# A change to a kernel

A Trainium2 kernel in raw Bass. Each change is traced through the code before it is run; then its result is given, and at the end why.

## The inputs

From the reference program:

~~~python
D_MODEL = 2048
BATCH = 1
SEQ = 256
DEPTH = 2
CHUNK = 64
N_A = DEPTH // 2
N_B = DEPTH - N_A
CONV_WIDTH = 31
SB_HEADS = 16
SB_HEAD_DIM = D_MODEL // SB_HEADS
Q_BLOCK = 128
PEER_HEADS = 8
N_KEYS = 128
N_EXPERTS = N_KEYS * N_KEYS
PEER_TOPK = 16
D_QUERY = 256
D_QHALF = D_QUERY // 2
TOKEN_BLOCK = 128
ALPHA = (2.0 * DEPTH) ** 0.25
DEEPNORM_BETA = (8.0 * DEPTH) ** -0.25
LN_EPS = 1e-5
kernel_name = "yoco_conformer_stickbreaking_peer"
_drawn_inputs = setup_inputs
def setup_inputs(seed: int = 0) -> dict:
    key = jax.random.key(seed)
    ks = jax.random.split(key, 20)
    D = D_MODEL
    f32 = jnp.float32
    nrm = lambda k, shape, scale: jax.random.normal(k, shape, f32) * scale
    return {
        "x": jax.random.normal(ks[0], (BATCH, SEQ, D), f32),
        "conv_w_in": nrm(ks[1], (N_A, D, 2 * D), D ** -0.5),
        "conv_b_in": nrm(ks[2], (N_A, 2 * D), 0.02),
        "conv_w_dw": nrm(ks[3], (N_A, CONV_WIDTH, 1, D), CONV_WIDTH ** -0.5),
        "conv_b_dw": nrm(ks[4], (N_A, D), 0.02),
        "conv_ln_g": 1.0 + nrm(ks[5], (N_A, D), 0.02),
        "conv_ln_b": nrm(ks[6], (N_A, D), 0.02),
        "conv_w_out": nrm(ks[7], (N_A, D, D), D ** -0.5 * DEEPNORM_BETA),
        "conv_b_out": nrm(ks[8], (N_A, D), 0.02),
        "attn_w_kv": jnp.concatenate([
            nrm(ks[9], (D, D), D ** -0.5),
            nrm(ks[10], (D, D), D ** -0.5 * DEEPNORM_BETA)], axis=1),
        "attn_w_q": nrm(ks[11], (N_B, D, D), D ** -0.5),
        "attn_w_o": nrm(ks[12], (N_B, D, D), D ** -0.5 * DEEPNORM_BETA),
        "peer_w_q": nrm(ks[13], (DEPTH, D, PEER_HEADS * D_QUERY), D ** -0.5),
        "peer_sub_keys": nrm(ks[14], (DEPTH, PEER_HEADS, 2, N_KEYS, D_QHALF), D_QHALF ** -0.5),
        "peer_u": nrm(ks[15], (DEPTH, N_EXPERTS, D), D ** -0.5),
        "peer_v": nrm(ks[16], (DEPTH, N_EXPERTS, D), DEEPNORM_BETA),
        "ln_g": 1.0 + nrm(ks[17], (DEPTH, 2, D), 0.02),
        "ln_b": nrm(ks[18], (DEPTH, 2, D), 0.02),
    }
def setup_inputs(seed=0):
    import zlib
    import numpy as np
    out = dict(_drawn_inputs(seed))
    spreads = {}
    factors = {}
    for name, (base, spread) in spreads.items():
        noise = np.random.default_rng([zlib.crc32(name.encode()), seed]).standard_normal(out[name].shape)
        drawn = base * np.exp(spread * noise) if base else spread * noise
        out[name] = __import__('jax').numpy.asarray(drawn.astype(out[name].dtype))
    for name, factor in factors.items():
        out[name] = (out[name] * factor).astype(out[name].dtype)
    return out
~~~

## The kernel

This version passes the check below. Parts that the changes do not touch are left out, as marked.

~~~python
from contextlib import ExitStack
import concourse.bass as bass
from concourse import mybir
F32 = mybir.dt.float32
F32R = mybir.dt.float32r
U32 = mybir.dt.uint32
ALU = mybir.AluOpType
ACT = mybir.ActivationFunctionType
AX_X = mybir.AxisListType.X
P = 128
LN_EPS = 1e-5
TOPK = 16
RING = 4
U_RING = 8
TURNED = (3, 7)
# ... lines 16 to 22 stand in the diff
PART_LOGITS = 1
PART_INDEX = 15
PART_STEPS = 18
PILOT = 4
# ... lines 27 to 29 left out
def build(nc, x, conv_w_in, conv_b_in, conv_w_dw, conv_b_dw, conv_ln_g, conv_ln_b, conv_w_out, conv_b_out,
          attn_w_kv, attn_w_q, attn_w_o, peer_w_q, peer_sub_keys, peer_u, peer_v, ln_g, ln_b, out):
    _, S, D = x.shape
    KC = D // P
    TB = S // P
# ... lines 35 to 37 left out
    LAYERS, PH, _, NKEY, DQ = peer_sub_keys.shape
    HC = PH * 2
    NEXP = peer_u.shape[1]
    SLOTS = PH * TOPK
    GROUPS = SLOTS // U_RING
    DOTTED = [s for s in range(U_RING) if s not in TURNED]
    NT, ND = len(TURNED), len(DOTTED)
# ... lines 45 to 50 stand in the diff
        return HEAD_STEPS * h + (PART_STEPS if h >= EARLY_HEADS else 0)
    def part_at(tb, half):
        n = 2 * tb + half
        return HEAD_STEPS * (PH if n else EARLY_HEADS) + PART_STEPS * n
    Q = D // 512
# ... lines 56 to 66 left out
    with ExitStack() as ctx:
        def sb(name, shape, dt=F32):
            return ctx.enter_context(nc.sbuf_tensor(name, shape, dt))
        def sem(name):
            return ctx.enter_context(nc.semaphore(name))
        ps = ctx.enter_context(nc.psum_tensor("ps", [P, 8, 512], F32))
# ... lines 73 to 75 left out
        x_chan_at = nc.sbuf_base
# ... lines 77 to 86 left out
        iota_f = sb("iota_f", [P, P])
        NB_IN = 2 * KC
# ... lines 89 to 95 left out
        index_v = sb("index_v", [P, TB, SLOTS], U32)
        gate = sb("gate", [P, TB, SLOTS])
        index_now = sb("index_now", [P, 2, U_RING], U32)
        index_add = sb("index_add", [P, 2, TB, G_RING // TB], U32)
        coef = sb("coef", [P, TB, SLOTS])
        logits = sb("logits", [P, PH, TOPK])
        row_j = sb("row_j", [P, 2, SLOTS], U32)
        row_f = sb("row_f", [P, 2, SLOTS])
        gsum = sb("gsum", [P, 2, PH])
        by_slot = sb("by_slot", [P, TB, 3, P])
        row_e = nc.alloc_sbuf_tensor_at("row_e", [P, TB, 2, SLOTS], F32, offset=vec_at)
        x_hi = nc.alloc_sbuf_tensor_at("x_hi", [P, KC, S], F32R, offset=x_chan_at)
        x_lo = nc.alloc_sbuf_tensor_at("x_lo", [P, KC, S], F32R, offset=work_at + 4 * 12288)
        conv_lo = nc.alloc_sbuf_tensor_at("conv_lo", [P, KC, S], F32R, offset=work_at + 4 * 4096)
        o_hi = nc.alloc_sbuf_tensor_at("o_hi", [P, KC, S], F32R, offset=work_at)
        o_lo = nc.alloc_sbuf_tensor_at("o_lo", [P, KC, S], F32R, offset=work_at + 4 * 8192)
        w_hi = nc.alloc_sbuf_tensor_at("w_hi", [P, 2, D], F32R, offset=ring_at + 4 * 2 * 2 * D)
        w_lo = nc.alloc_sbuf_tensor_at("w_lo", [P, 2, D], F32R, offset=ring_at + 4 * 3 * 2 * D)
        mix = [nc.alloc_sbuf_tensor_at("mix0", [P, NKEY, P], F32, offset=work_at),
# ... lines 115 to 120 stand in the diff
        all_v = nc.alloc_sbuf_tensor_at("all_v", [P, D_RING, HALF], F32, offset=ln_rows_at)
        def view(at, *shape):
            n = 1
            for d in shape:
                n *= d
            v = work[:, at:at + n]
# ... lines 127 to 174 left out
        g_row = [sem(f"g_row{i}") for i in range(G_RING)]
# ... lines 176 to 203 left out
        dot_x_turned, dot_x_taken = sem("dot_x_turned"), sem("dot_x_taken")
        u_turned, u_taken = sem("u_turned"), sem("u_taken")
        h_steps, h_taken = sem("h_steps"), sem("h_taken")
        g_used, d_used = sem("g_used"), sem("d_used")
# ... lines 208 to 213 stand in the diff
        v_taken = sem("v_taken")
        z_ready, rest_ready, o_ready = sem("z_ready"), sem("rest_ready"), sem("o_ready")
        z_abs, z_soft, z_logit, att_masked = sem("z_abs"), sem("z_soft"), sem("z_logit"), sem("att_masked")
        z_copied, z_log, att_exp, o_copied = sem("z_copied"), sem("z_log"), sem("att_exp"), sem("o_copied")
        u_tab = peer_u.rearrange("l e d -> (l e) d")
        v_tab = peer_v.rearrange("l e (c d) -> (l e c) d", c=2)
# ... lines 220 to 241 left out
        def add_tile(k):
            if k < 4:
                return work[:, 16384 + k * HALF:16384 + (k + 1) * HALF]
            return more_add[:, k - 4, :]
# ... lines 246 to 249 left out
        def mix_bank(tb, b):
            return 2 * tb + b
# ... lines 252 to 262 left out
        def _(sp):
# ... lines 264 to 278 left out
            for i, w in enumerate((conv_b_dw, conv_ln_g, conv_ln_b)):
                at = NB_IN + i * KC
                sp.dma_start(vec_raw[at:at + KC, :], w.rearrange("l (r p) -> (l r) p", p=P)).then_inc(vec_loaded, 16)
            taps_by_row = conv_w_dw.rearrange("l w o (c p) -> (l w o c) p", p=P)
            RT = W * KC // 4
# ... lines 284 to 351 left out
        def _(pool):
# ... lines 353 to 357 left out
            pool.affine_select(ident[:, :], ones[:, :], pattern=[[-1, P]], base=0, channel_multiplier=1,
                               compare_op=ALU.is_equal, fill=0.0).then_inc(consts, 1)
# ... lines 360 to 363 left out
            pool.tensor_copy(iota_f[:, :], iota_i).then_inc(consts, 1)
            pool.wait_ge(consts, 8)
            pool.tensor_scalar(alpha_ident[:, :], ident[:, :], ALPHA, None, ALU.mult).then_inc(consts, 1)
            STEPS = 2 * W - 1
            pool.sem_inc(pool_free, 1)
# ... lines 369 to 371 left out
            def convolve(first, last):
                with pool.Fori(first, last) as i:
                    pool.wait_ge(glu_done, i * 4 + 5)
                    pool.sem_inc(pool_tick, 1)
                    pool.wait_ge(pool_fed, i * 2 + 2)
                    pool.sem_inc(pool_tick, 1)
                    pool.wait_ge(pool_steps, i * STEPS + STEPS)
                    pool.sem_inc(pool_tick, 1)
                    pool.tensor_scalar(pool_sum, pool_pad[:, 0:S], pool_tap[:, 0:1], pool_tap[:, W:W + 1],
                                       ALU.mult, ALU.add).then_inc(pool_steps, 1)
# ... lines 382 to 388 left out
                    pool.sem_inc(pool_tick, 1)
# ... lines 390 to 404 left out
            for layer in range(LAYERS):
# ... lines 406 to 408 left out
                for tb in range(TB):
                    if tb == 0:
                        pool.wait_ge(w_split, U_WQ[layer] + HALVES)
                    for part in range(2):
# ... lines 413 to 419 stand in the diff
                                    pool.tensor_copy(index_now[:, half, :],
                                                     index[:, tb, bass.ds(i * (2 * U_RING) + (part * (SLOTS // 2) + half * U_RING), U_RING)]) \
                                        .then_inc(index_copied, 1)
                                    pool.wait_ge(index_copied, i * 2 + (copied + half + 1))
                                    pool.sem_inc(pool_tick, 1)
                                    for s in range(U_RING):
                                        if opening and half == 0 and s == RING:
                                            pool.wait_ge(proj, 2 * (P_WQ[layer] + PANELS))
                                        if s in TURNED:
                                            pool.wait_ge(u_turned, i * (4 * NT) + ((base + half) * (2 * NT) + 2 * TURNED.index(s) + 2))
                                        else:
                                            pool.wait_ge(u_used, i * (2 * ND) + ((base + half) * ND + DOTTED.index(s) + 1))
                                        pool.sem_inc(pool_tick, 1)
                                        pool.indirect_dma_start(
                                            u_tile(s), None, u_tab,
                                            bass.IndirectOffsetOnAxis(ap=index_now[:, half, s:s + 1], axis=0)).then_inc(u_row[s], 16)
                        if tb == 0 and part == 0:
                            gather(0, 1, True)
                            gather(1, groups // 2, False)
# ... lines 439 to 445 stand in the diff
                    pool.sem_inc(pool_tick, 1)
# ... lines 447 to 458 stand in the diff
                rest = SLOTS // per * per
                gather_adds(0, slice(rest, SLOTS), SLOTS - rest, copied + SLOTS // per + 1, layer * TILES + TB * rest + 1)
        @block.tensor
        def _(pe):
# ... lines 463 to 468 stand in the diff
                        pe.wait_ge(x_loaded, 16 * TB)
                    for j in range(KC // 4):
                        if n:
                            pe.wait_ge(ln_steps[n - 1], LN_STEPS * tb + LN_HEAD + j + 1)
                        for c in range(4):
                            mm = pe.transpose(ps[:, Q * tb + j, c * P:(c + 1) * P],
                                              x_tok[:, tb, (4 * j + c) * P:(4 * j + c + 1) * P], ident[:, :])
                        mm.then_inc(xt_ready, 1)
# ... lines 477 to 479 left out
            def multiply_chan(u, j):
                for k in range(KC):
                    for t, (w, xx) in enumerate(passes(k, u, x_hi, x_lo, slice(0, P), slice(0, S))):
                        mm = pe.matmul(ps[:, j, 0:S], w, xx, start=(k == 0 and t == 0), stop=(k == KC - 1 and t == 2))
                mm.then_inc(proj, 1)
            def split_chan(u0, taken0):
                with pe.Fori(0, HALVES // 8) as i:
# ... lines 487 to 490 left out
            def split_tok(u0, hi, lo, ready, add):
                def multiply(k, tb):
                    for q in range(Q):
                        if k == KC - 1 and q:
                            mm.then_inc(bank_sum, 1)
                        for t, (w, xx) in enumerate(passes(k, u0 + k, hi, lo, None, slice(tb * P, (tb + 1) * P))):
                            mm = pe.matmul(ps[:, Q * tb + q, :], xx, w[:, q * 512:(q + 1) * 512],
# ... lines 498 to 500 left out
                for k in range(KC):
                    pe.wait_ge(w_split, u0 + k + 1)
                    ready(k)
                    mm = multiply(k, 0)
                    if k < KC - 2:
                        multiply(k, 1).then_inc(proj, 1)
                mm.then_inc(first_sum, 1)
# ... lines 508 to 518 left out
            RT = W * KC // 4
            for r in range(4):
                mm = pe.transpose(ps[:, 7, r * RT:(r + 1) * RT], taps_raw[0:RT, r, :], ident[0:RT, 0:RT])
            mm.then_inc(vec_t, 1)
            def hidden(first, last):
                with pe.Fori(first, last) as i:
                    for pair in range(2):
                        for m in range(2):
                            bank = 2 * pair + m
                            pe.wait_ge(glu_done, i * 4 + (bank + 1))
                            for kind in range(2):
# ... lines 530 to 532 left out
                                for k in range(KC):
                                    mm = pe.matmul(ps[:, bank, kind * S:(kind + 1) * S], panel_chan(s)[:, k, m * P:(m + 1) * P],
                                                   x_chan[:, k, :], start=(k == 0), stop=(k == KC - 1))
                                mm.then_inc(proj, 1)
# ... lines 537 to 540 left out
            for k in range(PILOT):
                mm = pe.matmul(ps[:, 7, 0:S], pilot_ones, conv[:, k, :], start=(k == 0), stop=(k == PILOT - 1))
            mm.then_inc(ch_stat, 1)
# ... lines 544 to 553 left out
            for n, k in enumerate(CONV_ORDER):
                wait_shifted(pe, k)
                mm = pe.matmul(ps[:, 7, 0:S], mean_ones, conv[:, k, :], start=(n == 0), stop=(n == KC - 1), skip_group_check=True)
                if n == KC - 1:
                    mm.then_inc(ch_stat, 1)
                pe.wait_ge(squared, n + 1)
                mm = pe.matmul(ps[:, 6, 0:S], mean_ones, squares[:, k, :], start=(n == 0), stop=(n == KC - 1), skip_group_check=True)
            mm.then_inc(ch_stat, 1)
# ... lines 562 to 566 left out
            def peer(layer):
                turn_x(1 + 2 * layer)
                pe.wait_ge(sk_loaded, 16 * (layer + 1))
                for j in range(HC // 4):
                    pe.wait_ge(x_split, 16 * layer + j + 1)
                    for c in range(4):
                        mm = pe.transpose(ps[:, j, c * P:(c + 1) * P], sk_raw[:, 4 * j + c, :], ident[:, :])
                    mm.then_inc(sk_ready, 1)
                pe.wait_ge(x_split, 16 * layer + 8)
                pe.wait_ge(sk_taken, 4 * (layer + 1))
                with pe.Fori(0, PANELS // RING) as i:
                    for s in range(RING):
# ... lines 579 to 583 left out
                        for m in range(2):
                            j = 2 * s + m
                            pe.wait_ge(chunk_taken, i * 8 + (8 + 48 * layer + j + 1))
                            for tb in range(TB):
                                mm = pe.matmul(ps[:, j, S + tb * P:S + (tb + 1) * P], q_now[:, j, tb * P:(tb + 1) * P],
                                               sk_t[:, bass.ds(i * 8 + j, 1), :].rearrange("p a b -> p (a b)"),
                                               start=True, stop=True)
                            mm.then_inc(score_ready, 1)
                pe.wait_ge(score_taken, 8 + HC * (layer + 1))
                def turn_slots(tb):
                    pe.wait_ge(route[layer], part_at(tb, 1) + PART_INDEX)
                    n = layer * TB + tb
                    pe.wait_ge(mix_taken, 2 + BATCHES * n)
                    for c in range(2):
# ... lines 598 to 611 stand in the diff
                            k = h * (KC // 2) + c
                            mm = pe.transpose(turned_banks(h)[:, c, :], x_tok[:, tb, k * P:(k + 1) * P], ident[:, :])
                        mm.then_inc(dot_x_turned, 1)
                    pe.wait_ge(dot_x_taken, 2 * (layer * TB + tb + 1))
                def turned_dots(tb, i):
                    base = (layer * TB + tb) * GROUPS
                    for e, s in enumerate(TURNED):
                        n = base * NT + e
                        pe.wait_ge(u_row[s], i * 16 + (base + 1) * 16)
                        for h in range(2):
                            pe.wait_ge(u_taken, i * (2 * NT) + (2 * n + h + 1))
                            for c in range(KC // 2):
                                k = h * (KC // 2) + c
                                mm = pe.transpose(turned_banks(h)[:, c, :], u_tile(s)[:, k * P:(k + 1) * P], ident[:, :])
                            mm.then_inc(u_turned, 1)
                        pe.wait_ge(h_taken, i * NT + (n + 1))
                        for h in range(2):
                            pe.wait_ge(u_taken, i * (2 * NT) + (2 * n + h + 3))
                            for c in range(KC // 2):
                                mm = pe.matmul(ps[:, 2 + e, 0:P], u_chan[:, h, c, :], x_dot[:, h * (KC // 2) + c, :],
                                               start=(h == 0 and c == 0), stop=(h == 1 and c == KC // 2 - 1), skip_group_check=True)
                            mm.then_inc(h_steps, 1)
                turn_dot_x(0)
                with pe.Fori(0, GROUPS) as i:
                    turned_dots(0, i)
                turn_dot_x(1)
                turned_dots(1, 0)
# ... lines 639 to 655 stand in the diff
                        residual(tb, q)
                def weigh(row, tile):
                    for tb in range(TB):
                        for q in range(Q // 2, Q):
                            mm = pe.matmul(ps[:, dense_bank(tb, q), :], mix[tb][:, row, :], tile[:, q * 512 - HALF:(q + 1) * 512 - HALF],
                                           start=False, stop=True, skip_group_check=True)
                    return mm
# ... lines 663 to 667 left out
                for k in range(D_RING):
                    pe.wait_ge(v_last[k % 2], (2 * layer + k // 2 + 1) * 16)
                    mm = weigh(full * D_RING + k, last_v[:, k % 2, :]).then_inc(d_used, 1)
# ... lines 671 to 722 left out
        def _(act):
# ... lines 724 to 746 left out
            def exp_of(layer, tb, half):
                act.wait_ge(route[layer], part_at(tb, half) + PART_LOGITS)
                part = logits[:, half * (PH // 2):(half + 1) * (PH // 2), :]
# ... lines 750 to 756 left out
            with act.Fori(0, KC // 4) as i:
                for b in range(4):
                    act.wait_ge(proj, i * 8 + (2 * b + 2))
                    act.sem_inc(act_tick, 1)
                    act.wait_ge(glu_done, i * 4 + (b + 3))
                    act.sem_inc(act_tick, 1)
                    act.activation(sig[:, b % 2, :], ps[:, b, S:2 * S], ACT.Sigmoid,
                                   bias=vec[:, bass.ds(i * 4 + (KC + b), 1)]).then_inc(sig_ready, 1)
# ... lines 765 to 777 left out
            def swish(k):
# ... lines 779 to 782 left out
                act.activation(x_hi[:, k, :], conv[:, k, :], ACT.Copy).then_inc(ch_act, 1)
# ... lines 784 to 789 left out
            def peer(layer):
# ... lines 791 to 795 left out
                for j in range(4):
                    act.wait_ge(sk_ready, 4 * layer + j + 1)
                    act.activation(sk_t[:, 4 * j:4 * j + 4, :], ps[:, j, :].rearrange("p (a b) -> p a b", a=4),
                                   ACT.Copy).then_inc(sk_taken, 1)
                for c in range(0, HC, 2):
                    for m in range(c, c + 2):
# ... lines 802 to 804 left out
                        act.activation(q_now[:, m % 8, :], ps[:, m % 8, 0:S], ACT.Copy).then_inc(chunk_taken, 1)
                        if m + 2 < HALVES:
                            round_half(U_WQ[layer] + m + 2)
                    for m in range(c, c + 2):
                        act.wait_ge(score_ready, HC * layer + m + 1)
                        act.activation(score[:, :, m * NKEY:(m + 1) * NKEY],
                                       ps[:, m % 8, S:2 * S].rearrange("p (t k) -> p t k", t=TB), ACT.Copy).then_inc(score_taken, 1)
                    if c == 2 * EARLY_HEADS:
                        exp_of(layer, 0, 0)
                def take_slots(tb):
                    n = layer * TB + tb
                    act.wait_ge(u_used, ND * (1 + (n + 1) * GROUPS))
                    act.wait_ge(h_taken, NT * (1 + (n + 1) * GROUPS))
                    act.activation(coef[:, tb, :], coef[:, tb, :], ACT.Gelu).then_inc(gelu_done, 1)
                    act.wait_ge(slot_ready, n + 1)
# ... lines 820 to 833 stand in the diff
                        act.wait_ge(dot_x_turned, 2 * (layer * TB + tb) + h + 1)
                        act.activation(x_dot[:, h * (KC // 2):(h + 1) * (KC // 2), :], turned_banks(h), ACT.Copy).then_inc(dot_x_taken, 1)
                def take_turned(tb, i):
                    for e in range(NT):
                        n = (layer * TB + tb) * GROUPS * NT + e
                        for h in range(2):
                            act.wait_ge(u_turned, i * (2 * NT) + (2 * NT + 2 * n + h + 1))
                            act.sem_inc(act_tick, 1)
                            act.wait_ge(h_steps, i * (2 * NT) + (2 * n + h + 1))
                            act.sem_inc(act_tick, 1)
                            act.activation(u_chan[:, h, :, :], turned_banks(h), ACT.Copy).then_inc(u_taken, 1)
                take_dot_x(0)
                exp_of(layer, 0, 1)
                with act.Fori(0, GROUPS // 2) as i:
                    take_turned(0, i)
                exp_of(layer, 1, 0)
                with act.Fori(GROUPS // 2, GROUPS) as i:
                    take_turned(0, i)
                exp_of(layer, 1, 1)
                act.wait_ge(route[layer], part_at(1, 1) + PART_STEPS)
                take_dot_x(1)
                take_turned(1, 0)
# ... lines 856 to 866 stand in the diff
                with act.Fori(0, GROUPS - 2) as i:
                    weigh_pair(i)
                    take_turned(1, i + 2)
                with act.Fori(GROUPS - 2, BATCHES // 2) as i:
# ... lines 871 to 883 stand in the diff
            peer(0)
            for u in range(2):
                round_half(U_K + u)
            take_x(2)
            for u in range(U_K + 2, U_Q + 2):
                round_half(u)
                c = u - 2
                if c < U_V:
                    act.wait_ge(proj, IN_HALVES + c + 1)
                    act.activation(k_t[:, c - U_K, :], ps[:, c % 8, 0:S], ACT.Copy).then_inc(chunk_taken, 1)
                elif c == U_Q - 1:
                    act.wait_ge(first_sum, 2)
                    for b in range(8):
                        if b == Q:
                            act.wait_ge(proj, 2 * P_Q)
                        act.activation(v_tok[:, b // Q, (b % Q) * 512:(b % Q + 1) * 512], ps[:, b, :], ACT.Copy).then_inc(v_taken, 1)
            act.preload_act_table_set("natural_log_exp_and_others")
            for t in range(-1, HEADS + 3):
                if t + 3 < HEADS + 2:
                    round_half(U_Q + t + 3)
                if t + 1 < HEADS:
                    h = t + 1
                    act.wait_ge(proj, IN_HALVES + U_Q + h + 1)
                    act.activation(q_t[:, h, :], ps[:, 6 + h % 2, 0:S], ACT.Copy, scale=SCALE).then_inc(chunk_taken, 1)
# ... lines 908 to 911 left out
                if 0 <= t - 3:
                    h = t - 3
                    act.wait_ge(o_ready, h + 1)
                    act.activation(o_hi[:, h, :], ps[:, 4 + h % 2, 0:S], ACT.Copy).then_inc(o_copied, 1)
                if 0 <= t < HEADS:
                    h = t
                    act.wait_ge(z_abs, h + 1)
                    act.activation(soft[:, h % 3, :], soft[:, h % 3, :], ACT.Exp, scale=-1.0).then_inc(z_log, 1)
                    act.wait_ge(z_log, 2 * h + 1)
                    act.activation(soft[:, h % 3, :], soft[:, h % 3, :], ACT.Ln, bias=1.0).then_inc(z_log, 1)
                if t + 1 < HEADS:
# ... lines 923 to 926 left out
                    act.activation(att[:, h % 5, :], ps[:, h % 2, 0:AW], ACT.Copy).then_inc(z_copied, 1)
# ... lines 928 to 931 left out
        def _(dve):
            dve.sem_inc(u_used, ND)
            dve.sem_inc(h_taken, NT)
            dve.sem_inc(g_used, G_RING)
            dve.sem_inc(glu_done, 4)
# ... lines 937 to 939 left out
            STEPS = W + 1
            def convolve(first, last):
                with dve.Fori(first, last) as i:
                    def gated(b, to):
                        dve.wait_ge(sig_ready, i * 4 + (b + 1))
                        dve.scalar_tensor_tensor(out=to, in0=ps[:, b, 0:S], scalar=vec[:, bass.ds(i * 4 + b, 1)],
                                                 in1=sig[:, b % 2, :], op0=ALU.add, op1=ALU.mult).then_inc(glu_done, 1)
# ... lines 947 to 951 left out
                    for b in range(1, 4):
                        e = b % 2
                        at = b * STEPS
# ... lines 955 to 1024 left out
            def norm(n, tb, wait_bank):
                at = LN_STEPS * tb
# ... lines 1027 to 1062 left out
            def route_head(layer, h):
                done = route[layer]
                at = head_at(h)
# ... lines 1066 to 1074 left out
            def route_part(layer, tb, half):
                done = route[layer]
                at = part_at(tb, half)
# ... lines 1078 to 1107 left out
                dve.tensor_scalar(index_v[:, tb, slots], row_f[:, 0, slots], 2.0, float(2 * layer * NEXP), ALU.mult, ALU.add).then_inc(done, 1)
                dve.wait_ge(route_exp, 2 * TB * layer + 2 * tb + half + 1)
                dve.tensor_reduce(gsum[:, 0, heads], logits[:, heads, :], AX_X, ALU.add).then_inc(done, 1)
                dve.wait_ge(done, at + 16)
                dve.reciprocal(gsum[:, 1, heads], gsum[:, 0, heads]).then_inc(done, 1)
                dve.wait_ge(done, at + 17)
                dve.tensor_tensor(out=gate[:, tb, slots].rearrange("p (h k) -> p h k", k=TOPK), in0=logits[:, heads, :],
                                  in1=gsum[:, 1, heads].unsqueeze(2).to_broadcast([P, HH, TOPK]), op=ALU.mult).then_inc(done, 1)
                dve.wait_ge(done, at + 18)
            def x_low(n):
                for b in range(8):
                    tb, j = b // Q, b % Q
                    dve.wait_ge(xt_taken, 8 * n + b + 1)
                    part = (slice(None), slice(4 * j, 4 * j + 4), slice(tb * P, (tb + 1) * P))
                    dve.tensor_tensor(out=x_lo[part], in0=ps[:, b, :].rearrange("p (a b) -> p a b", a=4),
                                      in1=x_hi[part].bitcast(F32), op=ALU.subtract).then_inc(x_split, 1)
            def peer(layer):
# ... lines 1125 to 1131 left out
                def mixer_sum(tb, q):
                    if q == 0:
                        dve.wait_ge(g_used, G_RING + (layer + 1) * TILES - 1 + tb)
# ... lines 1135 to 1139 left out
                def dot(tb, s, landed_at, slot):
                    dve.wait_ge(u_row[s], landed_at)
                    dve.scalar_tensor_tensor(out=u_tile(s), in0=u_tile(s), scalar=1.0, in1=x_tok[:, tb, :],
                                             op0=ALU.mult, op1=ALU.mult, accum_out=coef[:, tb, slot]).then_inc(u_used, 1)
                def take_dot(tb, e, steps, slot):
                    dve.wait_ge(h_steps, steps)
                    block = ps[:, 2 + e, 0:P]
                    dve.scalar_tensor_tensor(out=block, in0=block, scalar=1.0, in1=ident[:, :],
                                             op0=ALU.mult, op1=ALU.mult, accum_out=coef[:, tb, slot]).then_inc(h_taken, 1)
                def dots(tb, first, last):
                    base = (layer * TB + tb) * GROUPS
                    with dve.Fori(first, last) as i:
                        for s in range(U_RING):
                            if s in TURNED:
                                e = TURNED.index(s)
                                take_dot(tb, e, i * (2 * NT) + (2 * ((base - 1) * NT + e) + 4), bass.ds(i * U_RING + s - U_RING, 1))
                            else:
                                dot(tb, s, i * 16 + (base + 1) * 16, bass.ds(i * U_RING + s, 1))
                def last_dot(tb, e):
                    s = TURNED[e]
                    take_dot(tb, e, 2 * (((layer * TB + tb + 1) * GROUPS - 1) * NT + e) + 4, slice(SLOTS - U_RING + s, SLOTS - U_RING + s + 1))
                def opening_dots(tb, first, last):
                    for s in range(first, last):
                        if s not in TURNED:
                            dot(tb, s, ((layer * TB + tb) * GROUPS + 1) * 16, slice(s, s + 1))
                        elif tb:
                            last_dot(tb - 1, TURNED.index(s))
                def weights(tb):
                    dve.wait_ge(gelu_done, layer * TB + tb + 1)
                    dve.tensor_tensor(out=coef[:, tb, :], in0=coef[:, tb, :], in1=gate[:, tb, :], op=ALU.mult).then_inc(coef_done, 1)
                def add(k, tb, n, slot):
                    dve.wait_ge(g_row[k], n[0])
# ... lines 1172 to 1184 stand in the diff
                    if h == PH - 1:
                        opening_dots(0, 0, RING)
                    route_head(layer, h)
                route_part(layer, 0, 1)
                opening_dots(0, RING, U_RING)
                dots(0, 1, GROUPS // 2)
                route_part(layer, 1, 0)
                dots(0, GROUPS // 2, GROUPS)
                route_part(layer, 1, 1)
                opening_dots(1, 0, U_RING)
                weights(0)
# ... lines 1196 to 1202 stand in the diff
                    last_dot(1, e)
                weights(1)
# ... lines 1205 to 1214 stand in the diff
                    for m in range(G_RING):
                        n = FIRST_ADDS + m
                        k = n % G_RING
                        add(k, n % TB, (i * 16 + (layer * uses[k] + n // G_RING + 1) * 16, i * G_RING + (G_RING + layer * TILES + n - 1)),
                            bass.ds(i * (G_RING // TB) + n // TB, 1))
# ... lines 1220 to 1227 left out
            for t in range(-1, HEADS + 3):
# ... lines 1229 to 1235 left out
                if 0 <= t < HEADS:
# ... lines 1237 to 1241 left out
                    dve.scalar_tensor_tensor(out=soft[:, h % 3, :], in0=z, scalar=-1.0, in1=z,
                                             op0=ALU.mult, op1=ALU.max).then_inc(z_abs, 1)
                if 0 <= t - 1 < HEADS:
# ... lines 1245 to 1251 left out
                    dve.tensor_tensor(out=diagonal, in0=diagonal, in1=causal[:, :].unsqueeze(1).to_broadcast([P, 2, P]),
                                      op=ALU.mult).then_inc(z_soft, 1)
                if 0 <= t - 2 < HEADS:
# ... lines 1255 to 1257 left out
                    dve.scalar_tensor_tensor(out=diagonal, in0=diagonal, scalar=1.0,
                                             in1=causal[:, :].unsqueeze(1).to_broadcast([P, 2, P]),
                                             op0=ALU.min, op1=ALU.mult).then_inc(att_masked, 1)
# ... lines 1261 to 1284 left out
~~~

## The check

Each version is built for the chip and then run in the instruction-level simulator with its race detector on. The run must end, and the outputs must be finite and agree with the reference within bounds. A version can fail by a data race, a semaphore race, a deadlock, NaN or inf, wrong values, a read of memory that it has not written, or a refusal by the build. The simulator fills memory that was never written with NaN and refuses most reads of bytes that still belong to an earlier tile.

## Change 1, to the kernel above

~~~diff
--- before.py
+++ after.py
@@ -16,7 +16,10 @@
 G_RING = 6
 D_RING = 4
 BATCH = 4
-FIRST_ADDS = 16
+SETS = 4
+PAIR = 2
+FIRST_ADDS = 10
+OPEN_GATHERS = 24
 LN_STEPS = 13
 LN_HEAD = 9
 HEAD_STEPS = 31
@@ -45,6 +48,7 @@
     HALF = D // 2
     TILES = TB * SLOTS
     BATCHES = P // BATCH
+    ROUNDS = P // (SETS * PAIR)
     ALPHA = (2.0 * LAYERS) ** 0.25
     SCALE = float(P) ** -0.5
     def head_at(h):
@@ -115,6 +119,7 @@
                nc.alloc_sbuf_tensor_at("mix1", [P, NKEY, P], F32, offset=ring_at)]
         hot_1 = nc.alloc_sbuf_tensor_at("hot_1", [P, 2, BATCH, P], F32, offset=x_chan_at)
         hot_2 = nc.alloc_sbuf_tensor_at("hot_2", [P, 2, BATCH, P], F32, offset=x_chan_at + 4 * 1024)
+        hot_set = nc.alloc_sbuf_tensor_at("hot_set", [P, SETS, 2, PAIR, P], F32, offset=x_chan_at)
         more_add = nc.alloc_sbuf_tensor_at("more_add", [P, 2, HALF], F32, offset=x_chan_at + 4 * 2048)
         x_dot = nc.alloc_sbuf_tensor_at("x_dot", [P, KC, P], F32, offset=x_chan_at + 4 * 2048)
         last_v = nc.alloc_sbuf_tensor_at("last_v", [P, 2, HALF], F32, offset=x_chan_at)
@@ -208,6 +213,8 @@
         gelu_done, coef_done = sem("gelu_done"), sem("coef_done")
         slot_ready, slot_taken = sem("slot_ready"), sem("slot_taken")
         hot_made, hot_ready = sem("hot_made"), sem("hot_ready")
+        set_made, set_weighed, set_weighed_pool = sem("set_made"), sem("set_weighed"), sem("set_weighed_pool")
+        set_used = sem("set_used")
         mix_ready, mix_taken = sem("mix_ready"), sem("mix_taken")
         x_scaled, dense_sum = sem("x_scaled"), sem("dense_sum")
         act_tick = sem("act_tick")
@@ -413,7 +420,7 @@
                         pool.wait_ge(route[layer], part_at(tb, part) + PART_INDEX)
                         groups = GROUPS // 2
                         base = (layer * TB + tb) * GROUPS + part * groups
-                        copied = layer * (TB * GROUPS + SLOTS // 3 + 1) + tb * GROUPS + part * groups
+                        copied = layer * (TB * GROUPS + SLOTS // 3 + 1 - OPEN_GATHERS // G_RING) + tb * GROUPS + part * groups
                         def gather(first, last, opening):
                             with pool.Fori(first, last) as i:
                                 for half in range(2):
@@ -439,7 +446,28 @@
                         else:
                             gather(0, groups // 2, False)
                 per = G_RING // TB
-                copied = layer * (TB * GROUPS + SLOTS // per + 1) + TB * GROUPS
+                opened = OPEN_GATHERS // G_RING
+                copied = layer * (TB * GROUPS + SLOTS // per + 1 - opened) + TB * GROUPS - opened
+                def gather_add(n):
+                    pool.wait_ge(g_used, layer * TILES + n + 1)
+                    pool.indirect_dma_start(
+                        add_tile(n % G_RING), None, v_tab,
+                        bass.IndirectOffsetOnAxis(ap=index_v[:, n % TB, n // TB:n // TB + 1], axis=0)).then_inc(g_row[n % G_RING], 16)
+                for n in range(G_RING):
+                    if n == 2:
+                        pool.wait_ge(h_steps, 2 + 2 * NT * GROUPS * TB * (layer + 1))
+                    gather_add(n)
+                pool.wait_ge(slot_taken, layer * TB + 2)
+                for r in range(ROUNDS):
+                    for m in range(SETS // 2, SETS):
+                        n = r * SETS + m
+                        pool.wait_ge(set_made, layer * ROUNDS * SETS + n + 1)
+                        pool.tensor_tensor(out=hot_set[:, m, 0, :, :], in0=hot_set[:, m, 0, :, :],
+                                           in1=by_slot[:, 1, 2, n * PAIR:(n + 1) * PAIR].unsqueeze(2).to_broadcast([P, PAIR, P]),
+                                           op=ALU.mult).then_inc(set_weighed_pool, 1)
+                    gather_add(G_RING + r)
+                for n in range(G_RING + ROUNDS, OPEN_GATHERS):
+                    gather_add(n)
                 def gather_adds(half, first_slot, count, copies, n):
                     pool.tensor_copy(index_add[:, half, :, 0:count], index_v[:, :, first_slot]).then_inc(index_copied, 1)
                     pool.wait_ge(index_copied, copies)
@@ -447,12 +475,10 @@
                     for k in range(TB * count):
                         pool.wait_ge(g_used, n + k)
                         pool.sem_inc(pool_tick, 1)
-                        if k == 2:
-                            pool.wait_ge(h_steps, 2 + 2 * NT * GROUPS * TB * (layer + 1))
                         pool.indirect_dma_start(
                             add_tile(k), None, v_tab,
                             bass.IndirectOffsetOnAxis(ap=index_add[:, half, k % TB, k // TB:k // TB + 1], axis=0)).then_inc(g_row[k], 16)
-                with pool.Fori(0, SLOTS // (2 * per)) as i:
+                with pool.Fori(opened // 2, SLOTS // (2 * per)) as i:
                     for half in range(2):
                         gather_adds(half, bass.ds(i * (2 * per) + half * per, per), per, i * 2 + (copied + half + 1),
                                     i * (2 * G_RING) + (layer * TILES + half * G_RING + 1))
@@ -463,6 +489,7 @@
             pe.sem_inc(d_used, D_RING)
             pe.sem_inc(u_turned, 2 * NT)
             pe.sem_inc(h_steps, 2)
+            pe.sem_inc(set_used, SETS)
             def turn_x(n):
                 for tb in range(TB):
                     if n == 0 and tb == 0:
@@ -598,14 +625,23 @@
                         pe.transpose(ps[:, slot_bank(tb), c * P:(c + 1) * P], row_e[:, tb, c, :], ident[:, :])
                     pe.wait_ge(coef_done, n + 1)
                     pe.transpose(ps[:, slot_bank(tb), 2 * P:3 * P], coef[:, tb, :], ident[:, :]).then_inc(slot_ready, 1)
-                def mix_pair(tb, i):
-                    at = (layer * TB + tb) * BATCHES
+                def mix_pair(i):
                     for b in range(2):
-                        pe.wait_ge(hot_ready, i * 2 + (at + b + 1))
-                        pe.wait_ge(mix_taken, i * 2 + (at + b + 1))
+                        pe.wait_ge(hot_ready, i * 2 + (layer * BATCHES + b + 1))
+                        pe.wait_ge(mix_taken, i * 2 + (layer * TB * BATCHES + b + 1))
                         for k in range(BATCH):
-                            mm = pe.matmul(ps[:, mix_bank(tb, b), k * P:(k + 1) * P], hot_2[:, b, k, :], hot_1[:, b, k, :], start=True, stop=True)
+                            mm = pe.matmul(ps[:, mix_bank(0, b), k * P:(k + 1) * P], hot_2[:, b, k, :], hot_1[:, b, k, :], start=True, stop=True)
                         mm.then_inc(mix_ready, 1)
+                def mix_round(i):
+                    for m in range(SETS):
+                        at = layer * ROUNDS * SETS // 2 + m % 2 + 1
+                        pe.wait_ge(set_weighed if m < SETS // 2 else set_weighed_pool, i * (SETS // 2) + at)
+                        if m % 2 == 0:
+                            pe.wait_ge(mix_taken, i * 2 + ((layer * TB + 1) * BATCHES + m // 2 + 1))
+                        for k in range(PAIR):
+                            at = (m % 2 * PAIR + k) * P
+                            mm = pe.matmul(ps[:, mix_bank(1, m // 2), at:at + P], hot_set[:, m, 1, k, :], hot_set[:, m, 0, k, :], start=True, stop=True)
+                        mm.then_inc(set_used, 1)
                 def turn_dot_x(tb):
                     for h in range(2):
                         for c in range(KC // 2):
@@ -639,17 +675,17 @@
                 turn_slots(0)
                 turned_dots(1, 1)
                 with pe.Fori(0, GROUPS - 2) as i:
-                    mix_pair(0, i)
+                    mix_pair(i)
                     turned_dots(1, i + 2)
                 with pe.Fori(GROUPS - 2, BATCHES // 2) as i:
-                    mix_pair(0, i)
+                    mix_pair(i)
                 turn_slots(1)
                 for tb in range(TB):
                     for q in range(Q // 2):
                         mm = residual(tb, q)
                     mm.then_inc(x_scaled, 1)
-                with pe.Fori(0, BATCHES // 2) as i:
-                    mix_pair(1, i)
+                with pe.Fori(0, ROUNDS) as i:
+                    mix_round(i)
                 pe.wait_ge(mix_taken, 2 + BATCHES * TB * (layer + 1))
                 for tb in range(TB):
                     for q in range(Q // 2, Q):
@@ -820,14 +856,16 @@
                     act.activation(by_slot[:, tb, :, :], ps[:, slot_bank(tb), 0:3 * P].rearrange("p (a b) -> p a b", a=3), ACT.Copy) \
                        .then_inc(slot_taken, 1)
                 def take_mix(tb, i, b):
-                    at = (layer * TB + tb) * BATCHES
-                    act.wait_ge(mix_ready, i * 2 + (at + b + 1))
+                    if tb == 0:
+                        act.wait_ge(mix_ready, i * 2 + (layer * BATCHES + b + 1))
+                    else:
+                        act.wait_ge(set_used, i * SETS + (SETS + layer * ROUNDS * SETS + 2 * b + 2))
                     act.activation(mix[tb][:, :, bass.ds(i * (2 * BATCH) + b * BATCH, BATCH)],
                                    ps[:, mix_bank(tb, b), :].rearrange("p (k a) -> p a k", k=BATCH), ACT.Copy).then_inc(mix_taken, 1)
-                def weigh_hot(tb, i, b):
+                def weigh_hot(i, b):
                     for k in range(BATCH):
                         last = act.activation(hot_1[:, b, k, :], hot_1[:, b, k, :], ACT.Copy,
-                                              scale=by_slot[:, tb, 2, bass.ds(i * (2 * BATCH) + (b * BATCH + k), 1)])
+                                              scale=by_slot[:, 0, 2, bass.ds(i * (2 * BATCH) + (b * BATCH + k), 1)])
                     last.then_inc(hot_ready, 1)
                 def take_dot_x(tb):
                     for h in range(2):
@@ -856,11 +894,11 @@
                 take_slots(0)
                 act.wait_ge(slot_taken, layer * TB + 1)
                 take_turned(1, 1)
-                made = layer * TB * 2 * BATCHES
+                made = layer * 2 * BATCHES
                 def weigh_pair(i):
                     for b in range(2):
                         act.wait_ge(hot_made, i * 4 + (made + 2 * b + 2))
-                        weigh_hot(0, i, b)
+                        weigh_hot(i, b)
                         if b:
                             take_mix(0, i, 0)
                     take_mix(0, i, 1)
@@ -871,13 +909,23 @@
                     weigh_pair(i)
                 take_slots(1)
                 act.wait_ge(slot_taken, layer * TB + 2)
-                made = (layer * TB + 1) * 2 * BATCHES
-                with act.Fori(0, BATCHES // 2) as i:
-                    for b in range(2):
-                        act.wait_ge(hot_made, i * 4 + (made + 2 * b + 2))
-                        weigh_hot(1, i, b)
-                        if b:
-                            take_mix(1, i, 0)
+                def weigh_set(i, m):
+                    act.wait_ge(set_made, i * SETS + (layer * ROUNDS * SETS + m + 1))
+                    for k in range(PAIR):
+                        last = act.activation(hot_set[:, m, 0, k, :], hot_set[:, m, 0, k, :], ACT.Copy,
+                                              scale=by_slot[:, 1, 2, bass.ds(i * (SETS * PAIR) + (m * PAIR + k), 1)])
+                    last.then_inc(set_weighed, 1)
+                def weigh_round(i, first):
+                    weigh_set(i, 0)
+                    if not first:
+                        take_mix(1, i - 1, 1)
+                    weigh_set(i, 1)
+                    take_mix(1, i, 0)
+                with act.Fori(0, 1) as i:
+                    weigh_round(i, True)
+                with act.Fori(1, ROUNDS) as i:
+                    weigh_round(i, False)
+                with act.Fori(ROUNDS - 1, ROUNDS) as i:
                     take_mix(1, i, 1)
                 for tb in range(TB):
                     norm(2 * layer + 1, tb)
@@ -1172,13 +1220,22 @@
                     dve.wait_ge(g_used, n[1])
                     dve.scalar_tensor_tensor(out=add_sum(tb), in0=add_tile(k), scalar=coef[:, tb, slot], in1=add_sum(tb),
                                              op0=ALU.mult, op1=ALU.add).then_inc(g_used, 1)
-                def masks(tb, b):
-                    if layer or tb or b:
-                        dve.wait_ge(mix_ready, (layer * TB + tb) * BATCHES + b - 1)
+                def masks(b):
+                    if layer or b:
+                        dve.wait_ge(mix_ready, layer * BATCHES + b - 1)
+                    if layer and b < 2:
+                        dve.wait_ge(set_used, SETS + layer * ROUNDS * SETS)
                     for c, hot_c in enumerate((hot_1, hot_2)):
                         dve.tensor_tensor(out=hot_c[:, b % 2, :, :], in0=iota_f[:, :].unsqueeze(1).to_broadcast([P, BATCH, P]),
-                                          in1=by_slot[:, tb, c, b * BATCH:(b + 1) * BATCH].unsqueeze(2).to_broadcast([P, BATCH, P]),
+                                          in1=by_slot[:, 0, c, b * BATCH:(b + 1) * BATCH].unsqueeze(2).to_broadcast([P, BATCH, P]),
                                           op=ALU.is_equal).then_inc(hot_made, 1)
+                def mask_set(r, m):
+                    n = layer * ROUNDS * SETS + r * SETS + m
+                    t = (r * SETS + m) * PAIR
+                    dve.wait_ge(set_used, n + 1)
+                    by_m = by_slot[:, 1, 0:2, t:t + PAIR].unsqueeze(3).to_broadcast([P, 2, PAIR, P])
+                    dve.tensor_tensor(out=hot_set[:, m, :, :, :], in0=iota_f[:, :].unsqueeze(1).unsqueeze(1).to_broadcast([P, 2, PAIR, P]),
+                                      in1=by_m, op=ALU.is_equal).then_inc(set_made, 1)
                 for h in range(PH):
                     if h == EARLY_HEADS:
                         route_part(layer, 0, 0)
@@ -1196,7 +1253,7 @@
                 dots(1, 1, 2)
                 dve.wait_ge(slot_taken, layer * TB + 1)
                 for b in range(BATCHES):
-                    masks(0, b)
+                    masks(b)
                     if b < 28 and b % 2:
                         dots(1, 2 + b // 2, 3 + b // 2)
                 for e in range(NT):
@@ -1205,10 +1262,11 @@
                 uses = [-(-(TILES - k) // G_RING) for k in range(G_RING)]
                 dve.wait_ge(slot_taken, layer * TB + 2)
                 dve.wait_ge(x_scaled, (layer + 1) * TB)
-                for b in range(BATCHES):
-                    masks(1, b)
-                    if b % 2:
-                        n = b // 2
+                dve.wait_ge(mix_ready, (layer + 1) * BATCHES)
+                for n in range(ROUNDS):
+                    for m in range(SETS):
+                        mask_set(n, m)
+                    if n < FIRST_ADDS:
                         add(n % G_RING, n % TB, ((layer * uses[n % G_RING] + n // G_RING + 1) * 16, G_RING + layer * TILES + n - 1),
                             slice(n // TB, n // TB + 1))
                 with dve.Fori(0, (TILES - FIRST_ADDS) // G_RING) as i:
~~~

### Trace

1. Inventory, in diff order.
 - Constants: `FIRST_ADDS` 16 to 10; `SETS`=4, `PAIR`=2, `OPEN_GATHERS`=24; `ROUNDS`=128/8=16.
 - New view `hot_set` at `x_chan_at`.
 - New semaphores `set_made`, `set_weighed`, `set_weighed_pool`, `set_used`.
 - Pool: new base for `copied`; 24 static gathers from `index_v`, mixed with multiplies of sets 2 and 3; the `h_steps` wait moves to n == 2; the Fori starts at `opened // 2`.
 - PE: `set_used` starts at 4; `mix_pair` serves tb 0 only; `mix_round` fills banks 2 and 3 for tb 1.
 - ACT: `weigh_set` for sets 0 and 1, and `take_mix(1, ...)` on `set_used`.
 - DVE: `masks(b)` for tb 0; `mask_set` for tb 1, plus 10 early adds.

2. Do the view's bytes fit the old ones? `hot_set` holds 4*2*2*128 = 2048 floats per partition, exactly `hot_1` (1024) plus `hot_2` (1024), ending where `more_add` and `x_dot` begin. It overlaps both masks buffers. `dve.wait_ge(mix_ready, (layer + 1) * BATCHES)` holds the first `mask_set` until PE has read all 32 tb 0 batches. In the other direction, layer 1's first two `masks` wait for `set_used` 4+64, every set of layer 0. Both directions are ordered.

3. Is the `index_copied` arithmetic intact? One layer copies 32 times in the u gathers, then Fori(2, 21) makes 19*2 = 38, and the tail 1: 71 in all. The base is 32+42+1-4 = 71. At i=2, half 0, the wait is 4 + (32-4) + 1 = 33 in layer 0, the value after that copy. The tail waits for 28+42+1 = 71. Tiles: 24 opened, 19*12 = 228, tail 4, sum 256. The first dynamic group starts at slot 12, n=24. No tile is lost or repeated.

4. Static gather operands: `index_v[:, n % TB, n // TB:n // TB + 1]` is a [P, 1] U32 offset written by `route_part`. The index step is increment 15 (the next is gsum, then `done, at + 16`), and Pool waited for `part_at(tb, part) + PART_INDEX` for all four parts. The data exists before the read. The `h_steps` wait still comes before tile 2 and before `more_add` tiles 4 and 5, so `x_dot` has been consumed.

5. Set counts, first trip, layer 0. `set_used`=4, so `mask_set(0,0..3)` passes waits of 1..4 and makes `set_made` 4. ACT weighs sets 0 and 1 at `set_made` 1 and 2; Pool weighs 2 and 3 at `set_made` 3 and 4. PE waits `set_weighed` 1, 2 and `set_weighed_pool` 1, 2. `take_mix(1, 0, 0)` waits for `set_used` 4+2, the second half 4+4. With `mix_taken` starting at 2, PE's waits 33 and 34 for banks 2 and 3 are met after 32 tb 0 takes. The same formulas step by 4, 2 and 2 per round. These values agree.

6. Operand legality: the Pool multiply has SBUF input and output in F32, in place elementwise, with by_slot broadcast; no PSUM, which GPSIMD cannot access according to the Trainium skill's PSUM page. `mask_set` uses three free dimensions, two of them with zero step in in0. The Trainium skill does not say how the builder counts those, beyond a three-pattern layout with 3-D patterns; three free dimensions show no excess in the printed code.

7. Does interleaving gathers with multiplies on Pool create a cycle? `gather_add(n)` begins with `pool.wait_ge(g_used, layer * TILES + n + 1)`. DVE starts `g_used` at 6, and each `add` gives 1. Hence gather n needs n-5 adds complete, that is adds 0..n-6. Inside the rounds the call is `gather_add(G_RING + r)`, so round r needs `g_used` r+7, adds 0..r.
 - r=0: needs 7; DVE issues add 0 after the four masks of round 0. Met.
 - r=5: needs 12; add 5 follows round 5's masks. Met.
 - r=9: needs 16; add 9 is the last for which `if n < FIRST_ADDS:` holds. Met, value 16.
 - r=10: needs 17, so add 10. In round 10 the test `10 < 10` is false, and the next add is in the later Fori, after all sixteen rounds.

8. Can DVE reach that Fori while Pool stands at r=10? Pool has weighed sets 42 and 43 (round 10) before blocking. PE therefore uses sets up to 43, giving `set_used` 4+44 = 48. DVE's round 11 waits for n+1 = 45, 46, 47, 48: all met, so sets 44..47 are masked. ACT weighs 44 and 45; PE uses both, `set_used` 50. DVE round 12: `mask_set(12, 0)` needs 49 and `mask_set(12, 1)` needs 50, met. `mask_set(12, 2)` needs 51, which means set 46 (round 11, m=2) must be used. PE's `mix_round(11)` at m=2 waits for `set_weighed_pool` 11*2+1 = 23. Pool has given 22; number 23 comes from round 11, behind the blocked `gather_add(16)`.

9. The ring: Pool waits for DVE's add 10; DVE waits for PE's use of set 46; PE waits for Pool's multiply of set 46. Could another increment free it? `g_used` rises only in `add` and in the initial 6 among the printed lines; `mixer_sum` waits for `G_RING + (layer + 1) * TILES - 1 + tb`, which matches one increment per add with nothing extra. ACT holds only sets 0 and 1 and cannot provide `set_weighed_pool`. Timing does not help: the missing add is later in DVE's own program than the blocked mask, and Pool's gather wait precedes the multiply in Pool's program.

10. Remaining places. The later add Fori runs (256-10)/6 = 41 trips exactly, with `i * 16` per tile, which matches `uses`; it is never reached. The last takes in `Fori(ROUNDS - 1, ROUNDS)` complete the 32 tb 1 takes on paper. SP's `last_v` loading lines are left out, so their waits cannot be judged. None of these lines gives `g_used` a seventeenth count.

11. Weighing. The space, index and set counts agree, and no unordered access was found before this point. The cycle in layer 0 at round 10 to 12 is fixed by program order and semaphore values, on every schedule. The forecast is a deadlock: Pool at `g_used` 17, DVE at `set_used` 51, PE at `set_weighed_pool` 23.

Verdict before the run: it deadlocks (chance of passing: 4 in 100).

### Result

The version deadlocked.

~~~text
DeadlockException: Deadlock detected!
simulate(): machine quiescent with 17 timeline(s) still parked — deadlock:
  core 0 I-13843: parked on SemWait { wait: SyncWait { sync_type: semaphore, id: 190, ant_name: Some("set_used"), wait_mode: sem_ge_imm, wait_value: Some(51), wait_reg: None }, receive_overhead_ns: 7 }
  core 0 I-15883: parked on SemWait { wait: SyncWait { sync_type: semaphore, id: 180, ant_name: Some("d_used"), wait_mode: sem_ge_reg, wait_value: None, wait_reg: Some("SP_tmp_163") }, receive_overhead_ns: 0 }
  core 0 I-16026: parked on SemWait { wait: SyncWait { sync_type: semaphore, id: 190, ant_name: Some("set_used"), wait_mode: sem_ge_reg, wait_value: None, wait_reg: Some("Activation_tmp_10342") }, receive_overhead_ns: 4 }
[cut]
~~~

## Trying a fix

Steps 7 to 9 found this fault. The `set_used` wait for 51 is `mask_set(12, 2)`, as step 8 counts. Pool may issue only `FIRST_ADDS` gathers between its multiplies; the rest must follow its last round. This keeps the ten early adds.

~~~diff
--- before.py
+++ after.py
@@ -466,6 +466,7 @@
                                            in1=by_slot[:, 1, 2, n * PAIR:(n + 1) * PAIR].unsqueeze(2).to_broadcast([P, PAIR, P]),
                                            op=ALU.mult).then_inc(set_weighed_pool, 1)
-                    gather_add(G_RING + r)
-                for n in range(G_RING + ROUNDS, OPEN_GATHERS):
+                    if r < FIRST_ADDS:
+                        gather_add(G_RING + r)
+                for n in range(G_RING + FIRST_ADDS, OPEN_GATHERS):
                     gather_add(n)
                 def gather_adds(half, first_slot, count, copies, n):
~~~

The last gather between multiplies is tile 15, which needs `g_used` 16, and add 9 supplies it. Pool then completes every multiply, so DVE reaches its loop and frees tiles 16 to 23. The 24 gathers, their order and the `index_copied` totals stay. The main risk is a left-out wait, such as one of SP's before `last_v`, that may still count on the old `mix_ready` total or miss the overlap with `hot_set`. Chance of passing: 85 in 100.

The patched version passed the check.

The run confirms that six gathers, tiles 16 to 21, can follow the last Pool multiply; the patched version was not run on a chip. The patch cures the fault and gives up only the place of tiles 16 to 20 between the multiplies. "frees tiles 16 to 23" in the forecast is loose: adds 10 to 17 free the ring slots which those gathers fill. "the rest must follow its last round" is too strict: DVE's last mask, `mask_set(15, 3)`, needs `set_used` 64, so Pool's multiplies up to round 14 are enough for DVE to reach its later loop, and tile 16 could be gathered between the multiplies of rounds 14 and 15. The `mix_ready` and `last_v` risk was a guess at left-out lines, and the check met no such fault.

## Why change 1 failed

The rule is semaphore arithmetic on an in-order queue: a refill may stand before another engine's work only if the release that it waits for does not depend on that work. The Trainium skill's hang guide lists an unsatisfiable set of semaphore waits as a hang cause; a chip would hang too. Before the change ACT weighed every batch of masks and Pool none, and a Pool gather of this phase waiting for `g_used` held back, in the printed lines, only Pool's own index copies and later gathers.

The trace in hindsight. Steps 7 to 9 decided it, and they hold. Recounted: 32+38+1=71 copies per layer, 24+228+4=256 tiles, 246/6=41 later trips. Step 9 limited its search for other `g_used` increments to printed lines; the deadlock bears that out. Step 6 left the builder's view of three free dimensions open; the version reached simulation, so that is settled for the builder. Step 10 left the `last_v` loads unjudged; the patched version settles them for the simulator only.

To carry over. When one in-order queue interleaves ring refills with work another engine needs, compare the number of refills placed inside the loop with the number of ring releases the consumer makes in that same loop, at the first trip where the two differ. A refill in excess deadlocks only if the consumer cannot reach its next release without work that stands behind that refill; the slack of the other ring, here one round of sets, decides how near the end of the loop it may stand.
